# Seven-product (Winograd) form for the MLP up-projection, with its weight loader, input sums and the SBUF reshuffle that makes room

A Trainium2 kernel in Tile, reviewed for correctness before it was run.

## The reference

~~~python
import jax, jax.numpy as jnp
from jax import lax
import numpy as np
D_MODEL = 1024
BATCH = 1
SEQ = 512
DEPTH = 2
A_HEADS = 16
A_KV_HEADS = 4
A_HEAD_DIM = 64
A_REP = A_HEADS // A_KV_HEADS
IDX_HEADS = 8
IDX_DIM = 64
IDX_TOPK_MAX = 256
Q_BLOCK = 128
A_Q = A_HEADS * A_HEAD_DIM
A_KV = A_KV_HEADS * A_HEAD_DIM
A_IN = A_Q + 2 * A_KV + IDX_HEADS * IDX_DIM + IDX_DIM + IDX_HEADS
A_SPLITS = (A_Q, A_Q + A_KV, A_Q + 2 * A_KV, A_Q + 2 * A_KV + IDX_HEADS * IDX_DIM,
            A_Q + 2 * A_KV + IDX_HEADS * IDX_DIM + IDX_DIM)
B_HEADS = 4
B_DK = D_MODEL // 2 // B_HEADS
B_DV = D_MODEL // B_HEADS
B_GATE_RANK = 16
B_GATE_TAU = 16.0
B_CHUNK = 64
B_QK = B_HEADS * B_DK
B_V = B_HEADS * B_DV
B_IN = 2 * B_QK + 2 * B_V + B_GATE_RANK
B_SPLITS = (B_QK, 2 * B_QK, 2 * B_QK + B_V, 2 * B_QK + 2 * B_V)
D_FF = 4 * D_MODEL
ROPE_THETA = 500000.0
ROT_DIM = A_HEAD_DIM // 4
LN_EPS = 1e-5
RMS_EPS = 1e-6
DN_ALPHA = (2 * DEPTH) ** 0.25
DN_BETA = (8 * DEPTH) ** -0.25
N_A_LAYERS = (DEPTH + 1) // 2
N_B_LAYERS = DEPTH // 2
kernel_name = 'hybrid_dsa_gla_deepnorm'
def layer_norm(x, g, b):
    xf = x.astype(jnp.float32)
    mu = jnp.mean(xf, axis=-1, keepdims=True)
    var = jnp.mean(jnp.square(xf - mu), axis=-1, keepdims=True)
    return ((xf - mu) * lax.rsqrt(var + LN_EPS) * g + b).astype(x.dtype)
def rotary_tables(positions):
    inv = ROPE_THETA ** (-jnp.arange(0, ROT_DIM, 2, dtype=jnp.float32) / ROT_DIM)
    ang = positions.astype(jnp.float32)[..., None] * inv
    return jnp.cos(ang), jnp.sin(ang)
def partial_rotary(t, cos, sin):
    half = cos.shape[-1]
    shape = cos.shape[:2] + (1,) * (t.ndim - 3) + (half,)
    c = cos.reshape(shape)
    s = sin.reshape(shape)
    t1 = t[..., :half].astype(jnp.float32)
    t2 = t[..., half:2 * half].astype(jnp.float32)
    return jnp.concatenate([(t1 * c - t2 * s).astype(t.dtype),
                            (t2 * c + t1 * s).astype(t.dtype),
                            t[..., 2 * half:]], axis=-1)
def dsa_mixer(x, cos, sin, w_in, w_o):
    bsz, L, _ = x.shape
    top_k = min(IDX_TOPK_MAX, L // 4)
    proj = x @ w_in
    q, k, v, iq, ik, iw = jnp.split(proj, A_SPLITS, axis=-1)
    q = partial_rotary(q.reshape(bsz, L, A_HEADS, A_HEAD_DIM), cos, sin)
    k = partial_rotary(k.reshape(bsz, L, A_KV_HEADS, A_HEAD_DIM), cos, sin)
    v = v.reshape(bsz, L, A_KV_HEADS, A_HEAD_DIM)
    iq = partial_rotary(iq.reshape(bsz, L, IDX_HEADS, IDX_DIM), cos, sin)
    ik = partial_rotary(ik, cos, sin)
    iw = iw.astype(jnp.float32) * IDX_HEADS ** -0.5
    key_idx = jnp.arange(L)
    def block(i):
        start = i * Q_BLOCK
        q_idx = start + jnp.arange(Q_BLOCK)
        iq_b = lax.dynamic_slice_in_dim(iq, start, Q_BLOCK, axis=1)
        iw_b = lax.dynamic_slice_in_dim(iw, start, Q_BLOCK, axis=1)
        s = jnp.einsum('bqhd,bsd->bqhs', iq_b, ik, preferred_element_type=jnp.float32) * IDX_DIM ** -0.5
        score = jnp.einsum('bqh,bqhs->bqs', iw_b, jax.nn.relu(s))
        causal = key_idx[None, :] <= q_idx[:, None]
        score = jnp.where(causal[None], score, -jnp.inf)
        _, sel = lax.top_k(score, top_k)
        valid = sel <= q_idx[None, :, None]
        k_sel = jax.vmap(lambda kk, ii: kk[ii])(k, sel)
        v_sel = jax.vmap(lambda vv, ii: vv[ii])(v, sel)
        q_b = lax.dynamic_slice_in_dim(q, start, Q_BLOCK, axis=1).reshape(bsz, Q_BLOCK, A_KV_HEADS, A_REP, A_HEAD_DIM)
        logits = jnp.einsum('bqgrd,bqkgd->bqgrk', q_b, k_sel, preferred_element_type=jnp.float32) * A_HEAD_DIM ** -0.5
        logits = jnp.where(valid[:, :, None, None, :], logits, -jnp.inf)
        p = jax.nn.softmax(logits, axis=-1)
        o = jnp.einsum('bqgrk,bqkgd->bqgrd', p.astype(v.dtype), v_sel)
        return o.reshape(bsz, Q_BLOCK, A_Q)
    out = lax.map(block, jnp.arange(L // Q_BLOCK))
    out = out.transpose(1, 0, 2, 3).reshape(bsz, L, A_Q)
    return out @ w_o
def gla_mixer(x, w_in, w_a2, b_a, g_norm, w_o):
    bsz, L, _ = x.shape
    n_c = L // B_CHUNK
    proj = x @ w_in
    q, k, v, r, a_low = jnp.split(proj, B_SPLITS, axis=-1)
    log_a = jax.nn.log_sigmoid((a_low @ w_a2 + b_a).astype(jnp.float32)) / B_GATE_TAU
    def to_chunks(t, d):
        return t.astype(jnp.float32).reshape(bsz, n_c, B_CHUNK, B_HEADS, d).transpose(1, 0, 3, 2, 4)
    qc = to_chunks(q, B_DK) * B_DK ** -0.5
    kc = to_chunks(k, B_DK)
    vc = to_chunks(v, B_DV)
    gc = to_chunks(log_a, B_DK)
    mask = jnp.tril(jnp.ones((B_CHUNK, B_CHUNK), dtype=bool))
    def step(state, inp):
        qi, ki, vi, gi = inp
        b = jnp.cumsum(gi, axis=2)
        b_last = b[:, :, -1:, :]
        diff = jnp.where(mask[None, None, :, :, None], b[:, :, :, None, :] - b[:, :, None, :, :], -jnp.inf)
        attn = jnp.einsum('bhid,bhjd,bhijd->bhij', qi, ki, jnp.exp(diff))
        intra = jnp.einsum('bhij,bhje->bhie', attn, vi)
        inter = jnp.einsum('bhid,bhde->bhie', qi * jnp.exp(b), state)
        new_state = jnp.exp(b_last)[:, :, 0, :, None] * state + jnp.einsum('bhjd,bhje->bhde', ki * jnp.exp(b_last - b), vi)
        return new_state, intra + inter
    state0 = jnp.zeros((bsz, B_HEADS, B_DK, B_DV), jnp.float32)
    _, outs = lax.scan(step, state0, (qc, kc, vc, gc))
    o = outs.transpose(1, 0, 3, 2, 4).reshape(bsz, L, B_HEADS, B_DV)
    o = o * lax.rsqrt(jnp.mean(jnp.square(o), axis=-1, keepdims=True) + RMS_EPS) * g_norm
    gate = jax.nn.silu(r.astype(jnp.float32).reshape(bsz, L, B_HEADS, B_DV))
    y = (o * gate).reshape(bsz, L, B_V).astype(x.dtype)
    return y @ w_o
def squared_relu_mlp(x, w_up, w_down):
    return jnp.square(jax.nn.relu(x @ w_up)) @ w_down
def setup_inputs(seed: int = 0) -> dict:
    key = jax.random.key(seed)
    ks = jax.random.split(key, 16)
    f32 = jnp.float32
    def nrm(k, shape, fan_in, scale=1.0):
        return jax.random.normal(k, shape, f32) * (scale * fan_in ** -0.5)
    x = jax.random.normal(ks[0], (BATCH, SEQ, D_MODEL), f32)
    positions = jnp.broadcast_to(jnp.arange(SEQ, dtype=jnp.int32), (BATCH, SEQ))
    a_w_in = nrm(ks[1], (N_A_LAYERS, D_MODEL, A_IN), D_MODEL)
    a_w_o = nrm(ks[2], (N_A_LAYERS, A_Q, D_MODEL), A_Q, DN_BETA)
    b_w_in = nrm(ks[3], (N_B_LAYERS, D_MODEL, B_IN), D_MODEL)
    b_w_a2 = nrm(ks[4], (N_B_LAYERS, B_GATE_RANK, B_QK), B_GATE_RANK)
    b_b_a = 0.1 * jax.random.normal(ks[5], (N_B_LAYERS, B_QK), f32)
    b_g_norm = 1.0 + 0.02 * jax.random.normal(ks[6], (N_B_LAYERS, B_DV), f32)
    b_w_o = nrm(ks[7], (N_B_LAYERS, B_V, D_MODEL), B_V, DN_BETA)
    ln_mix_g = 1.0 + 0.02 * jax.random.normal(ks[8], (DEPTH, D_MODEL), f32)
    ln_mix_b = 0.02 * jax.random.normal(ks[9], (DEPTH, D_MODEL), f32)
    mlp_w_up = nrm(ks[10], (DEPTH, D_MODEL, D_FF), D_MODEL)
    mlp_w_down = nrm(ks[11], (DEPTH, D_FF, D_MODEL), D_FF, DN_BETA)
    ln_mlp_g = 1.0 + 0.02 * jax.random.normal(ks[12], (DEPTH, D_MODEL), f32)
    ln_mlp_b = 0.02 * jax.random.normal(ks[13], (DEPTH, D_MODEL), f32)
    return {'x': x, 'positions': positions, 'a_w_in': a_w_in, 'a_w_o': a_w_o,
            'b_w_in': b_w_in, 'b_w_a2': b_w_a2, 'b_b_a': b_b_a, 'b_g_norm': b_g_norm, 'b_w_o': b_w_o,
            'ln_mix_g': ln_mix_g, 'ln_mix_b': ln_mix_b, 'mlp_w_up': mlp_w_up, 'mlp_w_down': mlp_w_down,
            'ln_mlp_g': ln_mlp_g, 'ln_mlp_b': ln_mlp_b}
def reference(x, positions, a_w_in, a_w_o, b_w_in, b_w_a2, b_b_a, b_g_norm, b_w_o,
              ln_mix_g, ln_mix_b, mlp_w_up, mlp_w_down, ln_mlp_g, ln_mlp_b):
    cos, sin = rotary_tables(positions)
    h = x
    for i in range(DEPTH):
        j = i // 2
        if i % 2 == 0:
            mix = dsa_mixer(h, cos, sin, a_w_in[j], a_w_o[j])
        else:
            mix = gla_mixer(h, b_w_in[j], b_w_a2[j], b_b_a[j], b_g_norm[j], b_w_o[j])
        h = layer_norm(DN_ALPHA * h + mix, ln_mix_g[i], ln_mix_b[i])
        h = layer_norm(DN_ALPHA * h + squared_relu_mlp(h, mlp_w_up[i], mlp_w_down[i]), ln_mlp_g[i], ln_mlp_b[i])
    return h
_drawn_inputs = setup_inputs
def setup_inputs(seed=0):
    import zlib
    import numpy as np
    out = dict(_drawn_inputs(seed))
    spreads = {}
    factors = {'b_b_a': 5.9, 'b_g_norm': 8.0}
    for name, (base, spread) in spreads.items():
        noise = np.random.default_rng([zlib.crc32(name.encode()), seed]).standard_normal(out[name].shape)
        drawn = base * np.exp(spread * noise) if base else spread * noise
        out[name] = __import__('jax').numpy.asarray(drawn.astype(out[name].dtype))
    for name, factor in factors.items():
        out[name] = (out[name] * factor).astype(out[name].dtype)
    return out
~~~

## The kernel before

This version passed the check below.

Parts that the change does not touch are left out, as marked.

~~~python
from contextlib import ExitStack
import concourse.bass as bass
import concourse.tile as tile
from concourse import mybir
F32 = mybir.dt.float32
F32R = mybir.dt.float32r
I32 = mybir.dt.int32
U8 = mybir.dt.uint8
BF16 = mybir.dt.bfloat16
AF = mybir.ActivationFunctionType
OP = mybir.AluOpType
PSUM = bass.MemoryType.PSUM
P = 128
SEQ = 512
NT = SEQ // P
DM = 1024
KT = DM // P
DEPTH = 2
DFF = 4 * DM
ALPHA = float((2 * DEPTH) ** 0.25)
LN_EPS = 1e-5
RMS_EPS = 1e-6
A_H, A_KV, A_D = 16, 4, 64
IDX_H = 8
TOP_K = min(256, SEQ // 4)
C_K = A_H * A_D
C_V = C_K + A_KV * A_D
C_IQ = C_V + A_KV * A_D
C_IK = C_IQ + IDX_H * A_D
C_IW = C_IK + A_D
A_IN = C_IW + IDX_H
B_H, B_DK, B_DV = 4, 128, 256
RANK = 16
TAU = 16.0
WIDE = (None, (8, 16), (2, 4))
BLOCK = 32
N_MASKS = 7
NEG_MASKED = -3.0e38
NEG_TAKEN = -3.4e38
NEG_SPLIT = -3.2e38
BIG = 1.0e30
W_BUFS = 6
RAW_BUFS = 4
ORDER = (1, 2, 3, 0)
WARM_UP = (4, 6)
STACKED = 2
LAG = 3
_CF = {}
def _consts():
    import numpy as np
    p = np.arange(P)[:, None]
    f = np.arange(P)[None, :]
    inv = (500000.0 ** (-np.arange(0, 16, 2, dtype=np.float64) / 16.0)).astype(np.float32)
    parts = [
# ... lines 55 to 57 left out
        ("cbias", np.where(f <= p, 0.0, -BIG)),
        ("reset", np.broadcast_to((np.arange(SEQ)[None, :] % P) > 0, (P, SEQ))),
    ]
    off = 0
    for name, a in parts:
        _CF[name] = (off, a.shape[1])
        off += a.shape[1]
    cf = np.concatenate([a.astype(np.float32) for _, a in parts], axis=1)
    k, q = p % BLOCK, f[:, :BLOCK]
# ... lines 67 to 76 left out
class Trunk:
    def __init__(self, tc, es):
        self.tc, self.nc = tc, tc.nc
        self.const = es.enter_context(tc.tile_pool(name="const", bufs=1))
        self.small = es.enter_context(tc.tile_pool(name="small", bufs=4))
        self.xt_p = es.enter_context(tc.tile_pool(name="xt", bufs=1))
        self.XT = self.xt_p.tile([P, 2, KT, SEQ], F32R, name="XT")
        self.raw_p = es.enter_context(tc.tile_pool(name="raw", bufs=RAW_BUFS))
        self.w_p = es.enter_context(tc.tile_pool(name="w", bufs=W_BUFS))
        self.mm = es.enter_context(tc.tile_pool(name="mm", bufs=3, space=PSUM))
        self.qk = es.enter_context(tc.tile_pool(name="qk", bufs=2, space=PSUM))
        self.po = es.enter_context(tc.tile_pool(name="po", bufs=1, space=PSUM))
        self.tp = es.enter_context(tc.tile_pool(name="tp", bufs=2, space=PSUM))
        self.big = es.enter_context(tc.tile_pool(name="big", bufs=4))
        self.sums = [self.const.tile([P, 2], F32, name=f"sums{t}") for t in range(NT)]
# ... lines 92 to 95 left out
    def fetch(self, w, r0, cols):
        raw = self.raw_p.tile([P, 2, 512], F32, name="raw")
        n = 0
        for c0, m in cols:
            self.nc.sync.dma_start(raw[:, :, n:n + m], w[r0:r0 + 2 * P, c0:c0 + m].rearrange("(k p) c -> p k c", p=P))
            n += m
        return raw[:, :, :n]
    def split(self, src):
        n = src.shape[2]
        hi = self.w_p.tile([P, 2, 512], F32R, name="w_hi")[:, :, :n]
        lo = self.w_p.tile([P, 2, 512], F32R, name="w_lo")[:, :, :n]
        self.nc.scalar.copy(hi, src)
        self.nc.vector.tensor_sub(lo, src, hi.bitcast(F32))
        return hi, lo
    def _load(self, i):
        panel = self.panels[i]
        if isinstance(panel, tuple):
            return self._load_forms(*panel)
        units = {}
        for ci, (w, r0, nk, cols) in enumerate(panel):
            for u in range(nk // 2):
                hi, lo = self.split(self.fetch(w, r0 + 2 * u * P, cols))
                for j in range(2):
                    units[(ci, 2 * u + j)] = (hi[:, j, :], lo[:, j, :])
        return units
    def _load_forms(self, w, r0):
        sub = self.nc.gpsimd.tensor_sub
        b11, b12, b22 = (self.fetch(w, r0 + r * P, [(c, 512)]) for r, c in ((0, 0), (0, 512), (2, 512)))
        f = {"b11": self.split(b11)}
        t1, t3 = b11, b12
        sub(t1, b12, b11)
        t2 = self.rx.tile([P, 2, 512], F32, name="t2")
        sub(t2, b22, t1)
        sub(t3, b22, b12)
        f["t2"] = self.split(t2)
        b21 = self.fetch(w, r0 + 2 * P, [(0, 512)])
        f["b21"] = self.split(b21)
        t4 = b21
        sub(t4, t2, b21)
        for name, t in (("t1", t1), ("t3", t3), ("b22", b22), ("t4", t4)):
            f[name] = self.split(t)
        return f
    def prefetch(self, n):
        while len(self.loaded) < min(len(self.panels), n):
            self.loaded.append(self._load(len(self.loaded)))
    def next_panel(self, ahead=1):
        self.prefetch(self.taken + 1 + ahead)
        u = self.loaded[self.taken]
# ... lines 144 to 146 left out
    def token_tiles(self):
        pair = [self.big.tile([P, 2, DM], F32, name="big") for _ in range(NT // 2)]
        return [pair[t // 2][:, t % 2, :] for t in range(NT)]
    def mm3(self, out, lhs, rhs, first, last, more=False):
        mmul = self.nc.tensor.matmul
        mmul(out, lhs[0], rhs[0], start=first, stop=False, skip_group_check=more)
        mmul(out, lhs[0], rhs[1], start=False, stop=False, skip_group_check=more)
        mmul(out, lhs[1], rhs[0], start=False, stop=last, skip_group_check=more)
    def later(self, f):
        self.pending.append((self.turns + self.depth, f))
    def flush(self, upto=None):
        while self.pending and (upto is None or self.pending[0][0] <= upto):
            self.pending.pop(0)[1]()
    def natural(self, units, t, c0, n, amid=None):
        ps = self.mm.tile([P, 512], F32, name="ps")
        tok = slice(t * P, (t + 1) * P)
        for k in range(KT):
            if amid and k == KT // 2:
                amid()
            w = units[(k // 4, k % 4)]
            self.mm3(ps[:, :n], (self.XT[:, 0, k, tok], self.XT[:, 1, k, tok]),
                     (w[0][:, c0:c0 + n], w[1][:, c0:c0 + n]), k == 0, k == KT - 1)
        self.turns += 1
        self.flush(self.turns)
        return ps
    def featmajor(self, units, c0, m, tok0, ntok):
        ps = self.mm.tile([P, 512], F32, name="ps")
        tok = slice(tok0, tok0 + ntok)
        for k in range(KT):
            w = units[(k // 4, k % 4)]
            self.mm3(ps[:m, :ntok], (w[0][:, c0:c0 + m], w[1][:, c0:c0 + m]),
                     (self.XT[:, 0, k, tok], self.XT[:, 1, k, tok]), k == 0, k == KT - 1)
        return ps
    def to_xt(self, src, t):
        nc = self.nc
        tok = slice(t * P, (t + 1) * P)
        for half in range(2):
            tps = self.tp.tile([P, 4, P], F32, name="tps")
            for j in range(4):
                k = half * 4 + j
                nc.tensor.transpose(tps[:, j, :], src[:, k * P:(k + 1) * P], self.ident)
            ks = slice(half * 4, half * 4 + 4)
            nc.scalar.copy(self.XT[:, 0, ks, tok], tps)
            nc.vector.tensor_sub(self.XT[:, 1, ks, tok], tps, self.XT[:, 0, ks, tok].bitcast(F32))
    def newton(self, r, v, n):
        nc = self.nc
        shape = [P, r.shape[1]]
        for _ in range(n):
            t = self.small.tile(shape, F32, name="nt")
# ... lines 196 to 198 left out
    def rsqrt(self, v, scale):
        nc = self.nc
        s = self.small.tile([P, 1], F32, name="rs")
        r = self.small.tile([P, 1], F32, name="rr")
        t = self.small.tile([P, 1], F32, name="nt1")
# ... lines 204 to 209 left out
    def rsqrt_bits(self, v):
        nc = self.nc
        shape = [P, v.shape[1]]
        i = self.small.tile(shape, I32, name="ri")
        r = self.small.tile(shape, F32, name="rr")
# ... lines 215 to 221 left out
    def squares(self, st, y, s, half, junk):
        nc = self.nc
        if half == 0:
            st["nc"] = self.small.tile([P, 1], F32, name="nc")
            st["q"] = self.small.tile([P, 2], F32, name="q")
            nc.vector.tensor_scalar(st["nc"], s[:, 0:1], -2.0 / DM, None, op0=OP.mult)
        cs = slice(half * 512, (half + 1) * 512)
        q = st["q"][:, half:half + 1]
        nc.scalar.activation(junk[:, cs], y[:, cs], AF.Square, bias=st["nc"], accum_out=q)
        if half == 0:
            nc.vector.tensor_scalar(q, q, LN_EPS * DM, None, op0=OP.add)
    def layer_norm(self, y, s, st, g, b, out=None):
        nc = self.nc
        d = self.small.tile([P, 1], F32, name="d")
        e = self.small.tile([P, 1], F32, name="e")
        nmu = self.small.tile([P, 1], F32, name="nmu")
        ve = self.small.tile([P, 1], F32, name="ve")
        nc.vector.tensor_sub(d, s[:, 0:1], s[:, 1:2])
        nc.vector.tensor_scalar(nmu, s[:, 0:1], s[:, 1:2], -1.0 / DM, op0=OP.add, op1=OP.mult)
        nc.vector.scalar_tensor_tensor(e, d, -1.0 / DM, d, op0=OP.mult, op1=OP.mult)
        nc.vector.tensor_scalar(ve, e, st["q"][:, 0:1], st["q"][:, 1:2], op0=OP.add, op1=OP.add)
        r = self.rsqrt(ve, 1.0 / DM)
        step = DM if out is None else DM // 2
        for c in range(0, DM, step):
            cs = slice(c, c + step)
            nc.vector.scalar_tensor_tensor(y[:, cs], y[:, cs], nmu, g[:, cs], op0=OP.add, op1=OP.mult)
            nc.vector.scalar_tensor_tensor(y[:, cs], y[:, cs], r, b[:, cs], op0=OP.mult, op1=OP.add)
            if out is not None:
                nc.sync.dma_start(out[:, cs], y[:, cs])
    def ln_params(self, pool, g, b):
        gb = pool.tile([P, 2, DM], F32, name="lngb")
        junk = pool.tile([P, DM], F32, name="junk")
        self.nc.gpsimd.dma_start(gb[:, 0, :], row_bcast(g, DM))
        self.nc.gpsimd.dma_start(gb[:, 1, :], row_bcast(b, DM))
        return gb, junk
    def out_first(self, u, t):
        ps = self.natural(u, t, 0, 512)
        self.accumulate(self.xn[t], self.sums[t], 0, ps, ALPHA)
    def out_second(self, g, b):
        with self.tc.tile_pool(name="gb", bufs=1) as gb_p:
            gb, junk = self.ln_params(gb_p, g, b)
            u = self.next_panel()
            for t in range(NT):
                y, st = self.xn[t], {}
                ps = self.natural(u, t, 0, 512)
                self.squares(st, y, self.sums[t], 0, junk)
                self.accumulate(y, self.sums[t], 1, ps, ALPHA)
                self.squares(st, y, self.sums[t], 1, junk)
                self.layer_norm(y, self.sums[t], st, gb[:, 0, :], gb[:, 1, :])
                self.to_xt(y, t)
    def mlp(self, ln_g, ln_b, out, aside=None):
        nc, tc = self.nc, self.tc
        G = DFF // 512
        with tc.tile_pool(name="mt", bufs=2) as mt, tc.tile_pool(name="form", bufs=8) as form_p, \
                tc.tile_pool(name="rx", bufs=1) as self.rx, tc.tile_pool(name="gb", bufs=1) as gb_p:
            gb, junk = self.ln_params(gb_p, ln_g, ln_b)
            u23 = self.big.tile([P, 4, 512], F32, name="big")
            u2, u3 = u23[:, 0:2], u23[:, 2:4]
            m7, m4 = [], []
            hidden, forms = {}, {}
            def up(g):
                u = self.next_panel()
                h2 = mt.tile([P, 4, SEQ], F32, name="h2")
                step = 256 if g == 0 else 512
                for a in range(0, SEQ, step):
                    for f in range(4):
                        ps = self.featmajor(u, f * P, P, a, step)
                        h = h2[:, f, a:a + step]
                        nc.scalar.activation(h, ps[:, :step], AF.Relu)
                        nc.vector.tensor_mul(h, h, h)
                hidden[g] = h2
            def pair(src, n):
                t = form_p.tile([P, 2, 512], F32R, name="form")
                t = t.rearrange("p c (k s) -> p c k s", k=n)
                nc.scalar.copy(t[:, 0], src)
                nc.vector.tensor_sub(t[:, 1], src, t[:, 0].bitcast(F32))
                return t
            def make_forms(g):
                h2 = hidden.pop(g)
                a11, a21 = h2[:, 0:2, 0:256], h2[:, 0:2, 256:512]
                a12, a22 = h2[:, 2:4, 0:256], h2[:, 2:4, 256:512]
                s = self.big.tile([P, 4, 2, 256], F32, name="big")
                nc.vector.tensor_add(s[:, 0], a21, a22)
                nc.vector.tensor_sub(s[:, 1], s[:, 0], a11)
                nc.vector.tensor_sub(s[:, 2], a11, a21)
                nc.vector.tensor_sub(s[:, 3], a12, s[:, 1])
                order = (("a11", a11), ("s2", s[:, 1]), ("a12", a12), ("s1", s[:, 0]), ("s3", s[:, 2]), ("s4", s[:, 3]),
                         ("a22", a22))
                forms[g] = {name: pair(x, 2) for name, x in order}
            def product(ps, a, w, j, first=True, last=True, more=False):
                tok = slice(j * P, (j + 1) * P)
                for k in range(2):
                    self.mm3(ps, (a[:, 0, k, tok], a[:, 1, k, tok]), (w[0][:, k, :], w[1][:, k, :]),
                             first and k == 0, last and k == 1, more)
            def down(g, amid=None):
                w = self.next_panel()
                A = forms.pop(g)
                L, R = slice(0, 512), slice(512, 1024)
                xn = self.xn
                mm, qk, po, tp = (self.mm, "ps"), (self.qk, "qk"), (self.po, "po"), (self.tp, "tps")
                def banks(*pools):
                    return [p.tile([P, 512], F32, name=n) for p, n in pools]
                def add(y, ps):
                    if g == 0:
                        nc.vector.scalar_tensor_tensor(y, y, ALPHA, ps, op0=OP.mult, op1=OP.add)
                    else:
                        nc.vector.tensor_add(y, y, ps)
                if g == 0:
                    m7.extend(banks(qk, qk))
                    m4.extend(banks(tp, tp))
                whole = dict(first=g == 0, last=g == G - 2)
                a, b = banks(mm, mm), banks(mm, po)
                for j in range(2):
                    product(a[j], A["a11"], w["b11"], j)
                    if g == 0:
                        nc.scalar.copy(u2[:, j], a[j])
                    else:
                        nc.vector.tensor_add(u2[:, j], u2[:, j], a[j])
                for j in range(2):
                    product(b[j], A["s2"], w["t2"], j)
                    nc.vector.tensor_add(u2[:, j], u2[:, j], b[j])
                for j in range(2):
                    product(a[j], A["a12"], w["b21"], j, first=False, more=True)
                    add(xn[j][:, L], a[j])
                if amid:
                    amid()
                d = banks(mm, po)
                for j in range(2):
                    product(d[j], A["s1"], w["t1"], j)
                    add(xn[2 + j][:, R], d[j])
                for j in range(2):
                    product(m7[j], A["s3"], w["t3"], j, **whole)
                for j in range(2):
                    product(d[j], A["s4"], w["b22"], j, first=False, more=True)
                    add(xn[j][:, R], d[j])
                for j in range(2):
                    product(m4[j], A["a22"], w["t4"], j, **whole)
            def combine():
                L, R = slice(0, 512), slice(512, 1024)
                add = nc.gpsimd.tensor_add
                xn = self.xn
                for j in range(2):
                    add(xn[j][:, R], xn[j][:, R], u2[:, j])
                    nc.vector.tensor_add(u3[:, j], u2[:, j], m7[j])
                for j in range(2):
                    nc.vector.scalar_tensor_tensor(xn[2 + j][:, L], xn[2 + j][:, L], ALPHA, m4[j],
                                                   op0=OP.mult, op1=OP.subtract)
                    for c in (R, L):
                        add(xn[2 + j][:, c], xn[2 + j][:, c], u3[:, j])
            def last_pairs():
                h2 = hidden.pop(G - 1)
                last.extend(pair(h2[:, f, None, :], 1) for f in range(4))
            def down_last():
                u = self.next_panel(ahead=0)
                for t in range(NT):
                    tok = slice(t * P, (t + 1) * P)
                    y, s, st = self.xn[t], self.sums[t], {}
                    for half in range(2):
                        ps = self.mm.tile([P, 512], F32, name="ps")
                        for k in range(4):
                            self.mm3(ps, (last[k][:, 0, 0, tok], last[k][:, 1, 0, tok]), u[(half, k)], k == 0, k == 3)
                        self.accumulate(y, s, half, ps, 1.0)
                        self.squares(st, y, s, half, junk)
                    self.layer_norm(y, s, st, gb[:, 0, :], gb[:, 1, :], None if out is None else out[tok, :])
                    if out is None:
                        self.to_xt(y, t)
                        if t in (0, NT - 1):
                            self.prefetch(self.taken + 1 + t // (NT - 1))
            last = []
            up(0)
            make_forms(0)
            for g in range(1, G):
                up(g)
                if aside and g == G // 2:
                    aside()
                if g < G - 1:
                    down(g - 1)
                    make_forms(g)
            down(G - 2, last_pairs)
            combine()
            down_last()
    def warm_up(self, z, n):
        for _ in range(n):
            ps = self.mm.tile([P, 512], F32, name="ps")
            self.nc.tensor.matmul(ps, z[:, :P], z, start=True, stop=True)
    def rotary_tables(self, rp, pos_i, inv, z):
        nc = self.nc
        cnt = [0]
        def T():
            cnt[0] += 1
            return rp.tile([P, NT, 8], F32, name=f"rot{cnt[0]}")
        pos_f = rp.tile([NT, P], F32, name="pos_f")
        nc.vector.tensor_copy(pos_f, pos_i)
        tps = self.tp.tile([P, 4, P], F32, name="tps")
# ... lines 416 to 424 left out
        magic = 12582912.0
        def rnd(src, scale, back):
            a, b = T(), T()
            nc.vector.tensor_scalar(a, src, scale, magic, op0=OP.mult, op1=OP.add)
            nc.vector.tensor_scalar(b, a, magic, back, op0=OP.subtract, op1=OP.mult)
            return b
# ... lines 431 to 434 left out
        r = ang
        for src, c in ((nh, c1), (nl, c1), (nh, c2), (nl, c2), (n, c3)):
            r2 = T()
            nc.vector.scalar_tensor_tensor(r2, src, -c, r, op0=OP.mult, op1=OP.add)
            r = r2
        lim = 3.1415925
# ... lines 441 to 448 left out
    def rotated(self, src, t, h):
        nc = self.nc
        src = src.rearrange("p (h d) -> p h d", d=64)
        dst = self.rt.tile([P, self.rt_h, 64], F32, name="nat")[:, :h, :]
        c = self.cos[:, t, None, None, :].to_broadcast([P, h, 2, 8])
# ... lines 454 to 456 left out
        a = self.rt.tile([P, self.rt_h, 2, 8], F32, name="rot_c")
        b = self.rt.tile([P, self.rt_h, 2, 8], F32, name="rot_s")
# ... lines 459 to 462 left out
    def stack_q(self, nat, h, dst):
        nc = self.nc
        hl = self.rt.tile([P, self.rt_h, P], F32R, name="hl")
        nc.scalar.copy(hl[:, :h, 0:64], nat)
        nc.vector.tensor_sub(hl[:, :h, 64:128], nat, hl[:, :h, 0:64].bitcast(F32))
        def turn():
            for a in range(0, h, 4):
                m = min(4, h - a)
                tps = self.tp.tile([P, 4, P], F32R, name="tps")
# ... lines 472 to 475 left out
    def stack_k(self, nat, h, dst):
        nc = self.nc
        hl = self.rt.tile([P, h, 2, 2, 64], F32R, name="dup")
# ... lines 479 to 482 left out
        def turn():
            for a in range(0, h, 2):
                m = min(2, h - a)
                tps = self.tp.tile([P, 4, P], F32R, name="tps")
# ... lines 487 to 492 left out
    def attention(self, x, xs):
        nc, tc = self.nc, self.tc
        with tc.tile_pool(name="att", bufs=1) as ap:
            qT = [self.big.tile([P, A_H, P], F32R, name="big") for _ in range(NT)]
            kT = ap.tile([P, A_KV, 2, SEQ], F32R, name="kT")
            vn = ap.tile([P, NT, A_KV, 65], F32, name="vn")
            nc.vector.memset(vn[:, :, :, 64:65], 1.0)
            sc = [None] + [ap.tile([P, (b + 1) * P], F32, name=f"sc{b}") for b in range(1, NT)]
            with tc.tile_pool(name="idx", bufs=1) as ip, tc.tile_pool(name="ir", bufs=2) as it, \
                    tc.tile_pool(name="idt", bufs=3) as self.rt:
                iqT = ip.tile([P, NT - 1, IDX_H, P], F32R, name="iqT")
                ikT = ip.tile([P, 2, SEQ], F32R, name="ikT")
                iw = ip.tile([P, NT, IDX_H], F32, name="iw")
                self.rt_h, self.depth = 5, 2
                def index_scores(b):
                    W = (b + 1) * P
                    for h in range(IDX_H):
                        ps = self.qk.tile([P, 512], F32, name="qk")
                        nc.tensor.matmul(ps[:, :W], iqT[:, b - 1, h, :], ikT[:, 0, :W], start=True, stop=False)
                        nc.tensor.matmul(ps[:, :W], iqT[:, b - 1, h, :], ikT[:, 1, :W], start=False, stop=True)
                        r = it.tile([P, 512], F32, name="r")
# ... lines 514 to 551 left out
            def top_k():
                for b in range(1, NT):
                    for i in range(TOP_K // 8):
                        m8 = self.small.tile([P, 8], F32, name="m8")
# ... lines 556 to 563 left out
            def logits(i, j):
                b, g = steps[i]
                W = (b + 1) * P
                mb = self.cbias if b == 0 else sc[b]
                if j == 0:
                    pr = pp.tile([P, 4, 512], F32, name="pr")
                    mx = self.small.tile([P, 4], F32, name="mx")
                    den = self.small.tile([P, 4], F32, name="den") if b >= STACKED else None
# ... lines 572 to 574 left out
                ps = self.qk.tile([P, 512], F32, name="qk")
# ... lines 576 to 585 left out
            def turn(i, kb):
                tps = self.tp.tile([P, 4, P], F32, name="tps")
                for j in range(4):
                    nc.tensor.transpose(tps[:, j, :], live[i][0][:, j, kb * P:(kb + 1) * P], self.ident)
                if steps[i][0] < STACKED:
                    pT = ptp.tile([P, 4, P], F32, name="pT")
                    nc.scalar.copy(pT, tps)
                    live[i, kb] = pT
                else:
                    ph = ptp.tile([P, 4, P], F32R, name="pT")
                    pl = ptp.tile([P, 4, P], F32R, name="pT")
# ... lines 597 to 599 left out
            def values(i):
                b, g = steps[i]
                po = self.po.tile([P, 512], F32, name="po")
# ... lines 603 to 611 left out
            def normalizer(b, g, den):
                if g == 0:
                    live["on"] = op_.tile([P, DM], F32, name="on")
                rc = self.small.tile([P, 4], F32, name="rc")
# ... lines 616 to 618 left out
            def split_v():
                vs = self.big.tile([P, NT * A_KV, 2, 64], F32R, name="big")
# ... lines 621 to 624 left out
            def values_t(i, kb):
                b, g = steps[i]
                if kb == 0:
                    live["o"] = self.mm.tile([P, 512], F32, name="ps")
# ... lines 629 to 636 left out
                if kb == b:
                    oT = ptp.tile([P, 4, P], F32, name="pT")
                    nc.scalar.copy(oT, ps.rearrange("p (j q) -> p j q", j=4))
                    def back():
                        po = self.po.tile([P, 512], F32, name="po").rearrange("p (j d) -> p j d", d=P)
# ... lines 642 to 673 left out
            with tc.tile_pool(name="rt", bufs=2) as self.rt, tc.tile_pool(name="p", bufs=2) as pp, \
                    tc.tile_pool(name="pT", bufs=8) as ptp, tc.tile_pool(name="on", bufs=1) as op_:
# ... lines 676 to 712 left out
    def gla(self, w3, ba, gn, masks, eye):
        nc, tc = self.nc, self.tc
        IT = 1.0 / TAU
        with tc.tile_pool(name="gla", bufs=1) as gp, tc.tile_pool(name="glt", bufs=2) as gt:
            v = self.token_tiles()
            gate = gp.tile([P, NT, DM], F32, name="gate")
            qT = gp.tile([P, B_H, SEQ], F32, name="gq")
            kT = gp.tile([P, B_H, SEQ], F32, name="gk")
            bT = gp.tile([P, B_H, SEQ], F32, name="gb")
            S = gp.tile([P, B_H, B_DV], F32, name="S")
            aT = gp.tile([3 * RANK, SEQ], F32R, name="aT")
            u = self.next_panel()
            u.update({(1, k): pair for (_, k), pair in self.next_panel().items()})
            for t in range(NT):
                ps = self.natural(u, t, 0, RANK + 332)
                nc.scalar.copy(v[t][:, 0:332], ps[:, RANK:RANK + 332])
                low = gt.tile([P, 3, RANK], F32R, name="low")
                nc.scalar.copy(low[:, 0:3:2, :], ps[:, None, 0:RANK].to_broadcast([P, 2, RANK]))
                nc.vector.tensor_sub(low[:, 1, :], ps[:, 0:RANK], low[:, 0, :].bitcast(F32))
                def turn(t=t, low=low):
                    tps = self.tp.tile([P, 4, P], F32R, name="tps")
# ... lines 734 to 737 left out
            def decay():
                self.flush()
                for h in range(B_H):
                    ps = self.qk.tile([P, 512], F32, name="qk")
# ... lines 742 to 760 left out
            AT = [gp.tile([P, B_H, P], F32, name=f"AT{c}") for c in range(NT)]
# ... lines 762 to 775 left out
            def queries(c, level):
                cs = slice(c * P, (c + 1) * P)
                b, q = bT[:, :, cs], qT[:, :, cs]
                Q = gt.tile([P, B_H, 192], F32, name="Q")
# ... lines 780 to 787 left out
                H, G = level
# ... lines 789 to 797 left out
            def prepare(c, level):
# ... lines 799 to 803 left out
                E = gt.tile([P, B_H, P], F32, name="E", bufs=3)
# ... lines 805 to 816 left out
            def apply(c, level):
                K, Q = ready.pop((c, level))
                if level in (64, 32):
                    ps = self.qk.tile([P, 512], F32, name="qk").rearrange("p (h s) -> p h s", s=P)
# ... lines 821 to 826 left out
                ps = self.qk.tile([P, 512], F32, name="qk")[:, :B_H * 64].rearrange("p (h s) -> p h s", s=64)
# ... lines 828 to 832 left out
                if level is None:
                    near[c] = gt.tile([P, B_H, BLOCK], F32, name="near")
# ... lines 835 to 849 left out
            def chunk_in(c):
                cs = slice(c * P, (c + 1) * P)
                b, q, k = bT[:, :, cs], qT[:, :, cs], kT[:, :, cs]
                eb = gt.tile([P, B_H, P], F32, name="E", bufs=3)
# ... lines 854 to 856 left out
                last = self.small.tile([P, B_H], F32, name="last")
                nc.vector.tensor_copy(last, eb[:, :, P - 1])
                if c < NT - 1:
                    kd = gt.tile([P, B_H, P], F32, name="E", bufs=3)
# ... lines 861 to 863 left out
                    tps = self.tp.tile([P, B_H, P], F32, name="tps")
# ... lines 865 to 868 left out
            def chunk_out(c, last):
# ... lines 870 to 873 left out
                ss = self.small.tile([P, B_H], F32, name="ss")
                os = []
                for a in range(0, B_H, 2):
                    pool, name = (self.po, "po") if a == 0 else (self.qk, "qk")
                    o = pool.tile([P, 512], F32, name=name).rearrange("p (h e) -> p h e", e=B_DV)
# ... lines 879 to 883 left out
                    junk = gt.tile([P, B_DV], F32, name="junk", bufs=1)
# ... lines 885 to 894 left out
                if c < NT - 1:
                    for a in range(0, B_H, 2):
                        ds = self.qk.tile([P, 512], F32, name="qk").rearrange("p (h e) -> p h e", e=B_DV)
                        for j in range(2):
                            nc.tensor.matmul(ds[:, j, :], k[:, a + j, :], vh[a + j], start=True, stop=True)
                        if c == 0:
                            nc.scalar.copy(S[:, a:a + 2, :], ds)
                        else:
                            for j in range(2):
                                h = a + j
# ... lines 905 to 908 left out
            def around(n, tile_work):
# ... lines 910 to 914 left out
                for w in todo:
                    apply(*w)
            for c0, steps in ((332, 1), (678, 2)):
                u = self.next_panel()
                for t in range(NT):
                    def value_tile():
                        ps = self.natural(u, t, 0, 346)
                        nc.scalar.copy(v[t][:, c0:c0 + 346], ps[:, :346])
                    around(steps, value_tile)
            for n in range(2):
                u = self.next_panel()
                for t in range(NT):
                    def gate_tile():
# ... lines 928 to 931 left out
                        g2 = gs.rearrange("p (h e) -> p h e", e=B_DV)
                        nc.gpsimd.tensor_tensor(g2, g2, gn[:, None, :].to_broadcast([P, 2, B_DV]), op=OP.mult)
                    if n == 1:
                        last = chunk_in(t)
                    around(2, gate_tile)
                    if n == 1:
                        chunk_out(t, last)
            u = self.next_panel()
            for t in range(NT):
                self.out_first(u, t)
def trunk_kernel(tc, x, positions, a_w_in, a_w_o, b_w_in, b_w_a2, b_b_a, b_g_norm, b_w_o,
                 ln_mix_g, ln_mix_b, mlp_w_up, mlp_w_down, ln_mlp_g, ln_mlp_b, cf, cu, out):
    nc = tc.nc
    x, out = x[0], out[0]
    wa, wao = a_w_in[0], a_w_o[0]
    wb, wbo = b_w_in[0], b_w_o[0]
    def panel(w, *cols):
        return [(w, 0, 4, cols), (w, 4 * P, 4, cols)]
    def mlp_panels(i):
        up = [panel(mlp_w_up[i], (g * 512, 512)) for g in range(DFF // 512)]
        dn = [(mlp_w_down[i], g * 512) for g in range(DFF // 512 - 1)]
        last = [(mlp_w_down[i], DFF - 512, 4, [(c, 512)]) for c in (0, 512)]
        seq = [up[0]]
        for g in range(1, DFF // 512):
            seq += [up[g], dn[g - 1]]
        return seq + [last]
    with ExitStack() as es:
        T = Trunk(tc, es)
        T.panels = ([panel(wa, (1856, 264)), panel(wa, (C_IQ, 320)), panel(wa, (C_K, 512)), panel(wa, (0, 512)),
                     panel(wa, (512, 512)), panel(wao, (0, 512)), panel(wao, (512, 512))] + mlp_panels(0)
                    + [[half] for half in panel(wb, (3072, RANK), (1024, 332))] + [panel(wb, (512, 512)), panel(wb, (0, 512)),
                       panel(wb, (1356, 346)), panel(wb, (1702, 346)),
                       panel(wb, (2048, 512)), panel(wb, (2560, 512)), panel(wbo, (0, 512)), panel(wbo, (512, 512))]
                    + mlp_panels(1))
        n_const = _CF["reset"][0]
        cft = T.const.tile([P, n_const], F32, name="cft")
# ... lines 968 to 971 left out
        T.ident_r = T.const.tile([P, P], F32R, name="ident_r")
        T.sin = T.const.tile([P, 2, NT, 8], F32, name="sin")
        T.cos = T.const.tile([P, NT, 8], F32, name="cos")
        xs = T.token_tiles()
        n_first = _CF["cmin"][0]
        with tc.tile_pool(name="rot", bufs=1) as rot:
            zeros = rot.tile([P, 512], BF16, name="zeros")
# ... lines 979 to 981 left out
            pos_i = rot.tile([NT, P], I32, name="pos_i")
            nc.sync.dma_start(pos_i, positions.rearrange("o (t p) -> (o t) p", p=P))
            nc.sync.dma_start(cft[:, :n_first], cf[:, :n_first])
            first = ORDER[0]
            nc.sync.dma_start(xs[first], x[first * P:(first + 1) * P, :])
            T.prefetch(1)
            T.rotary_tables(rot, pos_i, cslice("inv"), zeros)
            nc.vector.tensor_copy(T.ident_r, T.ident)
            T.to_xt(xs[first], first)
        for t in ORDER[1:]:
            nc.sync.dma_start(xs[t], x[t * P:(t + 1) * P, :])
        nc.sync.dma_start(cft[:, n_first:], cf[:, n_first:n_const])
        T.attention(x, xs)
        T.out_second(ln_mix_g[0], ln_mix_b[0])
        with tc.tile_pool(name="glc", bufs=1) as gc:
            ba = gc.tile([P, B_H], F32, name="ba")
            gn = gc.tile([P, B_DV], F32, name="gn")
            T.reset = gc.tile([P, SEQ + 180], F32, name="reset")[:, :SEQ]
            masks = gc.tile([P, N_MASKS * 16], U8, name="masks")
            eye = gc.tile([P, 2, 16], F32, name="eye")
            w3 = gc.tile([3 * RANK, B_H * B_DK], F32R, name="w3")
            def constants():
                with tc.tile_pool(name="glm", bufs=1) as gm:
                    wa2 = gm.tile([3 * RANK, B_H * B_DK], F32, name="wa2")
                    mf = gm.tile([P, N_MASKS * 16 + 32], F32, name="mf")
                    for i in range(3):
                        nc.sync.dma_start(wa2[i * RANK:(i + 1) * RANK, :], b_w_a2[0])
                    nc.sync.dma_start(mf, cu)
                    nc.sync.dma_start(gn, row_bcast(b_g_norm[0], B_DV))
                    nc.sync.dma_start(T.reset, cf[:, n_const:])
                    nc.sync.dma_start(ba, b_b_a[0].rearrange("(h p) -> p h", p=P))
                    nc.scalar.copy(w3, wa2)
                    nc.vector.tensor_sub(w3[2 * RANK:, :], wa2[2 * RANK:, :], w3[2 * RANK:, :].bitcast(F32))
                    nc.vector.tensor_copy(masks, mf[:, :N_MASKS * 16])
                    nc.vector.tensor_copy(eye, mf[:, N_MASKS * 16:].rearrange("p (two m) -> p two m", two=2))
                    nc.scalar.mul(gn, gn, 0.5)
            T.mlp(ln_mlp_g[0], ln_mlp_b[0], None, constants)
# ... lines 1019 to 1021 left out
_INS = ['x', 'positions', 'a_w_in', 'a_w_o', 'b_w_in', 'b_w_a2', 'b_b_a', 'b_g_norm', 'b_w_o',
        'ln_mix_g', 'ln_mix_b', 'mlp_w_up', 'mlp_w_down', 'ln_mlp_g', 'ln_mlp_b']
def kernel(**inputs):
    import numpy as _np
    import concourse.bacc as _bacc
    import concourse.tile as _tile
    from concourse import mybir as _mybir
    from concourse.bass_utils import run_bass_kernel_spmd as _run
    nc = _bacc.Bacc("TRN2", target_bir_lowering=False, num_devices=1)
    arrays, args = {}, []
    def add(name, a):
        arrays[f"in_{name}_dram"] = a
        args.append(nc.dram_tensor(f"in_{name}_dram", a.shape, _mybir.dt.from_np(a.dtype), kind="ExternalInput").ap())
# ... lines 1035 to 1039 left out
    args.append(nc.dram_tensor("out_0_dram", (1, SEQ, DM), F32, kind="ExternalOutput").ap())
    with _tile.TileContext(nc) as tc:
        trunk_kernel(tc, *args)
    r = _run(nc, [arrays], core_ids=[0])
    return r.results[0]["out_0_dram"]
~~~

## The change

From the third group of 512 hidden features on, the up-projection is computed with seven quarter-size products instead of eight. `_load_up` forms the weight sums, `x_sums` forms the input sums once per layer, and `up_seven` combines the products partly inside PSUM and partly in `v`. Room comes from a single `h2` buffer, from layer-norm parameters that reuse the `xf` slots, from T1 stored over the unused XT quarter, and from GLA constants staged in a `raw` tile.

~~~diff
--- before.py
+++ after.py
@@ -44,8 +44,9 @@
 ORDER = (1, 2, 3, 0)
 WARM_UP = (4, 6)
 STACKED = 2
 LAG = 3
+PLAIN = 2
 _CF = {}
 def _consts():
     import numpy as np
     p = np.arange(P)[:, None]
@@ -109,9 +110,9 @@
         return hi, lo
     def _load(self, i):
         panel = self.panels[i]
         if isinstance(panel, tuple):
-            return self._load_forms(*panel)
+            return (self._load_up if panel[0] is None else self._load_forms)(*panel[-2:])
         units = {}
         for ci, (w, r0, nk, cols) in enumerate(panel):
             for u in range(nk // 2):
                 hi, lo = self.split(self.fetch(w, r0 + 2 * u * P, cols))
@@ -133,8 +134,34 @@
         t4 = b21
         sub(t4, t2, b21)
         for name, t in (("t1", t1), ("t3", t3), ("b22", b22), ("t4", t4)):
             f[name] = self.split(t)
+        return f
+    def _load_up(self, w, c0):
+        quarter = "p a (b c) -> p (a b) c"
+        def fetch(i, j):
+            raw = self.raw_p.tile([P, 2, 512], F32, name="raw")
+            self.nc.sync.dma_start(raw.rearrange(quarter, c=256),
+                                   w[j * 512:(j + 1) * 512, c0 + i * 256:c0 + (i + 1) * 256]
+                                   .rearrange("(k p) c -> p k c", p=P))
+            return raw
+        def split(t):
+            return [x.rearrange(quarter, c=256) for x in self.split(t)]
+        sub = self.nc.gpsimd.tensor_sub
+        a11, a21, a22 = fetch(0, 0), fetch(1, 0), fetch(1, 1)
+        f = {"a11": split(a11)}
+        s1, s2, s3 = self.rx.tile([P, 2, 512], F32, name="t2"), a11, a21
+        self.nc.gpsimd.tensor_add(s1, a21, a22)
+        sub(s3, a11, a21)
+        sub(s2, s1, a11)
+        for name, t in (("s2", s2), ("s3", s3), ("s1", s1)):
+            f[name] = split(t)
+        a12 = fetch(0, 1)
+        f["a12"] = split(a12)
+        s4 = a12
+        sub(s4, a12, s2)
+        f["a22"] = split(a22)
+        f["s4"] = split(s4)
         return f
     def prefetch(self, n):
         while len(self.loaded) < min(len(self.panels), n):
             self.loaded.append(self._load(len(self.loaded)))
@@ -247,11 +274,15 @@
             nc.vector.scalar_tensor_tensor(y[:, cs], y[:, cs], nmu, g[:, cs], op0=OP.add, op1=OP.mult)
             nc.vector.scalar_tensor_tensor(y[:, cs], y[:, cs], r, b[:, cs], op0=OP.mult, op1=OP.add)
             if out is not None:
                 nc.sync.dma_start(out[:, cs], y[:, cs])
-    def ln_params(self, pool, g, b):
-        gb = pool.tile([P, 2, DM], F32, name="lngb")
-        junk = pool.tile([P, DM], F32, name="junk")
+    def ln_params(self, pool, g, b, name=None, shape=None):
+        if name:
+            gb, junk = (pool.tile([P, *shape], F32, name=name).rearrange("p c k s -> p c (k s)") for _ in range(2))
+            junk = junk[:, 0, :]
+        else:
+            gb = pool.tile([P, 2, DM], F32, name="lngb")
+            junk = pool.tile([P, DM], F32, name="junk")
         self.nc.gpsimd.dma_start(gb[:, 0, :], row_bcast(g, DM))
         self.nc.gpsimd.dma_start(gb[:, 1, :], row_bcast(b, DM))
         return gb, junk
     def out_first(self, u, t):
@@ -271,16 +302,81 @@
                 self.to_xt(y, t)
     def mlp(self, ln_g, ln_b, out, aside=None):
         nc, tc = self.nc, self.tc
         G = DFF // 512
-        with tc.tile_pool(name="mt", bufs=2) as mt, tc.tile_pool(name="form", bufs=8) as form_p, \
-                tc.tile_pool(name="rx", bufs=1) as self.rx, tc.tile_pool(name="gb", bufs=1) as gb_p:
-            gb, junk = self.ln_params(gb_p, ln_g, ln_b)
+        with tc.tile_pool(name="mt", bufs=1) as mt, tc.tile_pool(name="form", bufs=8) as form_p, \
+                tc.tile_pool(name="rx", bufs=1) as self.rx, tc.tile_pool(name="xf", bufs=3) as xf_p:
             u23 = self.big.tile([P, 4, 512], F32, name="big")
             u2, u3 = u23[:, 0:2], u23[:, 2:4]
             m7, m4 = [], []
             hidden, forms = {}, {}
+            def quarter(i, j):
+                return [self.XT[:, c, i * 4:(i + 1) * 4, j * 256:(j + 1) * 256] for c in range(2)]
+            X = {}
+            def x_sums():
+                sub, add = nc.gpsimd.tensor_sub, nc.gpsimd.tensor_add
+                flat = {(i, j): [q.bitcast(F32) for q in quarter(i, j)] for i in range(2) for j in range(2)}
+                d = self.rx.tile([P, 2, 512], F32, name="t2").rearrange("p a (b s) -> p (a b) s", s=256)
+                t34 = self.big.tile([P, 4, 512], F32, name="big")
+                t = {n: x.rearrange("p a (b s) -> p (a b) s", s=256)
+                     for n, x in (("t1", u3), ("t2", u2), ("t3", t34[:, 0:2]), ("t4", t34[:, 2:4]))}
+                for n, a, b in (("t1", (0, 1), (0, 0)), ("t3", (1, 1), (0, 1))):
+                    sub(d, flat[a][1], flat[b][1])
+                    sub(t[n], flat[a][0], flat[b][0])
+                    add(t[n], t[n], d)
+                for n, a, b in (("t2", (1, 1), "t1"), ("t4", (1, 0), "t2")):
+                    sub(t[n], flat[a][0], t[b])
+                    add(t[n], t[n], flat[a][1])
+                for n in ("t3", "t2", "t4"):
+                    x = xf_p.tile([P, 2, 4, 256], F32R, name="xf")
+                    X[n] = x_split(t[n], [x[:, 0], x[:, 1]])
+                X["t1"] = t["t1"]
+            def x_split(src, to):
+                nc.scalar.copy(to[0], src)
+                nc.vector.tensor_sub(to[1], src, to[0].bitcast(F32))
+                return to
+            def up_seven(g):
+                w = self.next_panel()
+                h2 = mt.tile([P, 4, SEQ], F32, name="h2")
+                h11, h12 = h2[:, 0:2, 0:256], h2[:, 0:2, 256:512]
+                h21, h22 = h2[:, 2:4, 0:256], h2[:, 2:4, 256:512]
+                v = u3[:, 0].rearrange("p (f s) -> p f s", f=2)
+                def bank(pool, name):
+                    return pool.tile([P, 512], F32, name=name).rearrange("p (f s) -> p f s", f=2)
+                def product(ps, a, b, first=True):
+                    for f in range(2):
+                        fs = slice(f * P, (f + 1) * P)
+                        for k in range(4):
+                            self.mm3(ps[:, f, :], (a[0][:, k, fs], a[1][:, k, fs]), (b[0][:, k, :], b[1][:, k, :]),
+                                     first and k == 0, k == 3, not first)
+                def squared_relu(h, src):
+                    nc.scalar.activation(h, src, AF.Relu)
+                    nc.scalar.activation(h, h, AF.Square)
+                one = bank(self.mm, "ps")
+                product(one, w["a11"], quarter(0, 0))
+                nc.scalar.copy(v, one)
+                six = bank(self.mm, "ps")
+                product(six, w["s2"], X["t2"])
+                nc.vector.tensor_add(v, v, six)
+                seven = bank(self.mm, "ps")
+                product(seven, w["s3"], X["t3"])
+                nc.vector.tensor_add(h22, v, seven)
+                five = bank(self.po, "po")
+                product(five, w["s1"], X["t1"])
+                nc.vector.tensor_add(h22, h22, five)
+                squared_relu(h22, h22)
+                product(one, w["a12"], quarter(1, 0), first=False)
+                squared_relu(h11, one)
+                product(seven, w["a22"], X["t4"], first=False)
+                nc.vector.tensor_add(h21, v, seven)
+                squared_relu(h21, h21)
+                product(five, w["s4"], quarter(1, 1), first=False)
+                nc.vector.tensor_add(h12, v, five)
+                squared_relu(h12, h12)
+                hidden[g] = h2
             def up(g):
+                if g >= PLAIN:
+                    return up_seven(g)
                 u = self.next_panel()
                 h2 = mt.tile([P, 4, SEQ], F32, name="h2")
                 step = 256 if g == 0 else 512
                 for a in range(0, SEQ, step):
@@ -387,17 +483,21 @@
                         self.to_xt(y, t)
                         if t in (0, NT - 1):
                             self.prefetch(self.taken + 1 + t // (NT - 1))
             last = []
+            x_sums()
             up(0)
             make_forms(0)
             for g in range(1, G):
+                if g == PLAIN:
+                    X["t1"] = x_split(X["t1"], quarter(0, 1))
                 up(g)
                 if aside and g == G // 2:
                     aside()
                 if g < G - 1:
                     down(g - 1)
                     make_forms(g)
+            gb, junk = self.ln_params(xf_p, ln_g, ln_b, "xf", (2, 4, 256))
             down(G - 2, last_pairs)
             combine()
             down_last()
     def warm_up(self, z, n):
@@ -947,9 +1047,10 @@
     wb, wbo = b_w_in[0], b_w_o[0]
     def panel(w, *cols):
         return [(w, 0, 4, cols), (w, 4 * P, 4, cols)]
     def mlp_panels(i):
-        up = [panel(mlp_w_up[i], (g * 512, 512)) for g in range(DFF // 512)]
+        up = [panel(mlp_w_up[i], (g * 512, 512)) if g < PLAIN else (None, mlp_w_up[i], g * 512)
+              for g in range(DFF // 512)]
         dn = [(mlp_w_down[i], g * 512) for g in range(DFF // 512 - 1)]
         last = [(mlp_w_down[i], DFF - 512, 4, [(c, 512)]) for c in (0, 512)]
         seq = [up[0]]
         for g in range(1, DFF // 512):
@@ -1000,11 +1101,12 @@
             masks = gc.tile([P, N_MASKS * 16], U8, name="masks")
             eye = gc.tile([P, 2, 16], F32, name="eye")
             w3 = gc.tile([3 * RANK, B_H * B_DK], F32R, name="w3")
             def constants():
-                with tc.tile_pool(name="glm", bufs=1) as gm:
-                    wa2 = gm.tile([3 * RANK, B_H * B_DK], F32, name="wa2")
-                    mf = gm.tile([P, N_MASKS * 16 + 32], F32, name="mf")
+                if True:
+                    spare = T.raw_p.tile([P, 2, 512], F32, name="raw")
+                    wa2 = spare[:3 * RANK, 0, :]
+                    mf = spare[:, 1, :N_MASKS * 16 + 32]
                     for i in range(3):
                         nc.sync.dma_start(wa2[i * RANK:(i + 1) * RANK, :], b_w_a2[0])
                     nc.sync.dma_start(mf, cu)
                     nc.sync.dma_start(gn, row_bcast(b_g_norm[0], B_DV))
~~~

## The check

The check is the build for the chip, then a run in the instruction-level simulator with its race detector on. The run must end, and the outputs must be finite and agree with the reference within bounds. The ways it can end:

A. it passes
B. a data race: two accesses to the same memory (SBUF, PSUM or DRAM) that nothing orders, a PSUM bank conflict among them
C. a semaphore race: a wait that different increments can meet, or an increment or clear that is not ordered with a wait and can change what the wait sees
D. deadlock or hang: instructions wait on each other for ever, whether the build finds the cycle, the simulator stops, or the run times out
E. NaN or inf turns up in an output or on the way
F. wrong values: finite, but they differ from the reference by more than the check allows
G. a read of memory that was never written or still holds another tile's data, or an access out of bounds
H. the build refuses the kernel: no space, an operand or instruction that the hardware rules do not allow, or a check of the builder such as low-precision accumulation
I. the chip stops the program with an error

## The review, before the run

**Algebra.** With A = Wᵀ and B = Xᵀ, `_load_up` gives S1 = A21+A22, S2 = S1−A11, S3 = A11−A21 and S4 = A12−S2. The in-place order is right, because `sub(s3, a11, a21)` comes before `sub(s2, s1, a11)`. `x_sums` gives T1, T2, T3 and a negated T4 (B21−T2). The negation suits `nc.vector.tensor_add(h21, v, seven)`. C11, C12, C21 and C22 are right on paper.

**PSUM accumulation: the least trusted place.** `bank()` views one 2 KiB bank as `[P, 2, 256]`. `product` runs f = 0 over columns 0–255 and then f = 1 over columns 256–511, with start set by `first and k == 0` for each f. The Trainium skill's PSUM page says a starting matmul clears the written bits of the whole bank on the quadrants it writes, not only those of its own columns.

Trace `one`:
- f = 0 starts, accumulates P1 and sets its bits.
- f = 1, k = 0 starts and clears the bits of all 512 columns. Only columns 256–511 are set again. The f = 0 data stays, so `nc.scalar.copy(v, one)` is still correct.
- `product(one, w["a12"], quarter(1, 0), first=False)` then meets clear bits at f = 0. Its first matmul overwrites P1 instead of adding, while f = 1 adds properly.

The f = 0 half of C11 is therefore P2 alone. In the same way `seven` loses P7 in the f = 0 half of C21, and `five` loses P5 in the f = 0 half of C12. C22 is read before any second product and is right.

Three of the eight 128×256 blocks are wrong in each of the six groups g = 2..7, in both layers. The values are finite and of ordinary size. The group check does not object, because the resumed matmuls pass `not first` as `skip_group_check`. The existing `down` also resumes groups, but each of those covers a full 512-column bank with one start, so it is no precedent.

**PSUM slots.** m7 holds both `qk` banks and m4 both `tps` banks. `up_seven` uses three `mm` banks and one `po` bank, which fits.

**Weight slots.** Seven forms pass through six `w_hi`/`w_lo` slots. The load order a11, s2, s3, s1, a12, a22, s4 equals the order of use, so form 7 waits only for form 1. The four `raw` tiles of a panel match `RAW_BUFS = 4`. The rx `t2` tile is freed by splits and sums that never depend on a later panel. No cycle found.

**Other buffers.**
- `mt` with `bufs=1`: `make_forms(g)`, or `last_pairs`, is traced before the next `h2` is written, and h2(7) is the last. Safe.
- `big`: two xn pairs, u23 and t34 make four. The `s` of `make_forms` waits for t34, which is freed by the splits of T3 and T4.
- u3 holds T1 until `X["t1"] = x_split(X["t1"], quarter(0, 1))`, and `v` overwrites it only afterwards. B12 is not needed after the plain groups 0 and 1.
- u2 holds T2, which is split before `down(0)` overwrites it.
- The `xf` slots pass to gb and junk only after `up(7)`, and Tile orders the release.
- `spare` in `constants` takes a raw slot and is released after its copies. Both views are written before they are read.

**Shapes and engine rules.** The quarter rearranges give `[P, 4, 256]` on both sides of each DMA and for the views that each split returns. Vector instructions take one PSUM input each. GpSimd touches SBUF only. Everything read is fully written.

**Space.** `mt` falls 8 KiB, the 12 KiB `gb` pool goes, and `xf` adds 24 KiB, so the MLP scope grows by about 4 KiB. The removed `glm` pool gives back about 2.6 KiB of the earlier peak. Visible pools come to a little over 200 KiB against about 208 KiB, which is tight but plausible.

**Numerics.** The added sums keep a high/low split, so the rounding loss is small.

Chances: A 9%, B 1%, C 1%, D 4%, E 1%, F 77%, G 1%, H 5%, I 1%.

Forecast: F

## The result

The version gave wrong values.

~~~text
output 0 (1, 512, 1024): relative error 8.187e-01 (under 2e-2 is asked for); farthest at (0, 325, 49): 1.6941770315170288 for -2.4508519172668457
~~~

## Why

**The lines.** `up_seven` views one PSUM bank as two column halves, with `bank()` returning `.rearrange("p (f s) -> p f s", f=2)`. `product` fills the halves one after the other and passes mm3 the start flag `first and k == 0` for each `f`. So each first product raises start twice in one 2 KiB bank, once for columns 0–255 and once for columns 256–511.

Three of these banks are resumed later with `first=False`: `one`, `seven` and `five`.

**The events, for `one`.**
1. f = 0 starts, sums P1 into columns 0–255 and leaves their written bits set.
2. f = 1, k = 0 starts. That clears the bits of all 512 columns on all four quadrants. Only columns 256–511 get their bits back. The f = 0 data stays, so `nc.scalar.copy(v, one)` still reads a correct P1.
3. `product(one, w["a12"], quarter(1, 0), first=False)` reaches f = 0. Its first matmul finds clear bits and overwrites P1; the rest add to that. The f = 0 half ends as P2 alone. The f = 1 half adds as intended.

In the f = 0 half, `seven` loses P7 and `five` loses P5 in the same way. C22 is taken from `seven` and `five` before they are resumed, so it is right.

**Size.** In each of the six groups g = 2..7, tokens 0–255 get 256 of 512 pre-activations wrong (one 128-row block of C11, one of C21). Tokens 256–511 get 128 wrong (C12). That is 1536 and 768 of the 4096 hidden features.

The errors are large. With unit inputs and weights of variance 1/1024, a pre-activation has variance about 1. P5 = S1·T1 has about 512 · (2/1024) · 2 = 2, and P7 the same. Both MLP layers suffer, and the second layer's mixer also carries the first layer's errors between tokens. Every output column mixes all hidden features, so an error far above 2e-2 is expected. At the farthest point the difference is about 4.15. The message does not define its relative error, so 8.187e-01 is not derived exactly here.

No check raised anything. Resumed matmuls pass `not first` as `skip_group_check`, and each half's first group has already been closed by `k == 3`.

**Repair (none is shown; not run).** Raise start only on the first matmul in the bank, and relax the group check for the other half:

`first and k == 0 and f == 0, k == 3, not first or f > 0`

The first matmul of f = 1 then finds its bits cleared by f = 0's start, and overwrites. Both halves keep their bits, so the later `first=False` products add to both. This cures the arithmetic rather than hiding it. It relies on f = 0 being issued before f = 1, which is the code order; accesses to one bank of one tile are kept in order. Whether the relaxed check is needed for f = 1 is not shown.

**Not involved, by reading.** The order of sums in `_load_up`, the negated T4 with `nc.vector.tensor_add(h21, v, seven)`, T1 stored over `quarter(0, 1)`, `mt` with one buffer, the `xf` reuse and `spare` all check out. `down` resumes banks too, but there each product's matmuls cover all 512 columns, so one start serves the whole bank.

**Not settled.** No run isolates `up_seven`, so a second, smaller error behind this one cannot be excluded.

## On a chip

Yes: the Trainium skill's PSUM page reports, as measured on trn2, that a starting matmul clears the written bits of the whole 2 KiB bank on the quadrants it writes, and that a later matmul without start overwrites where the bit is clear. A chip would therefore lose the same partial products, with wrong numbers and no error raised; no chip run is shown.

## The review in hindsight

The review named the fault and the letter. The deciding step was to follow the written bits of `one` through both values of `f`, instead of stopping at the start flag of each half: "f = 1, k = 0 starts and clears the bits of all 512 columns. Only columns 256–511 are set again."

It then carried this to the later `first=False` products, named the three lost terms (P1, P7, P5), and saw why C22 and the early copy into `v` stay right. It also closed off the tempting precedent: `down` resumes groups as well, but with full-bank outputs.

One real gap is that it did not estimate the size of the error against the bound. A look at the variances (P5 and P7 about twice that of a correct pre-activation) would have shown that this was very unlikely to hide under 2e-2, and would have justified a higher chance than 77%.

## What to carry to other kernels

When a PSUM bank holds several column ranges that are started separately and resumed later, follow the written bits of the whole bank, not of each range. Every start clears the bits of all ranges on its quadrants, so a range filled earlier is overwritten, not added to, when it is resumed. Where the ranges are disjoint columns on the same quadrants, check that only the first matmul issued in that bank on those quadrants raises start, and that the order of issue is kept; a quadrant which that start does not write keeps its old bits. Data read before the resume looks right, and no error need be raised: here the comparison with the reference is what caught the loss.
